# A change to a kernel

A Trainium2 kernel in raw Bass. Each change is traced through the code before it is run; then its result is given, and at the end why.

## The inputs

From the reference program:

~~~python
D_MODEL = 2048
BATCH = 1
SEQ = 256
DEPTH = 2
N_HEADS = 32
HEAD_DIM = 64
SWA_KV_HEADS = 4
SWA_WINDOW = 128
Q_BLOCK = 128
NSA_KV_HEADS = 4
CMP_LEN = 32
CMP_STRIDE = 16
CMP_HIDDEN = 512
SEL_LEN = 64
SEL_TOPK = 16
NSA_WINDOW = 512
D_FF = 5632
CONV_WIDTH = 3
RMS_EPS = 1e-6
MASK_VALUE = -1e30
FORCE_VALUE = 1e30
N_MIXERS = 2
N_SWA_LAYERS = (DEPTH + 1) // 2
N_NSA_LAYERS = DEPTH // 2
SWA_IN = N_HEADS * HEAD_DIM + 2 * SWA_KV_HEADS * HEAD_DIM
NSA_IN = N_HEADS * HEAD_DIM + 6 * NSA_KV_HEADS * HEAD_DIM + 3 * N_HEADS
F32 = jnp.float32
kernel_name = 'hybrid_swa_sink_nsa_convffn'
_drawn_inputs = setup_inputs
def setup_inputs(seed: int = 0) -> dict:
    key = jax.random.key(seed)
    ks = iter(jax.random.split(key, 32))
    def rnd(shape, scale):
        return jax.random.normal(next(ks), shape, jnp.float32) * scale
    HD = N_HEADS * HEAD_DIM
    return {
        'x': rnd((BATCH, SEQ, D_MODEL), 1.0),
        'norm_g': 1.0 + rnd((DEPTH, 4, D_MODEL), 0.02),
        'swa_w_in': rnd((N_SWA_LAYERS, D_MODEL, SWA_IN), D_MODEL ** -0.5),
        'swa_b_in': rnd((N_SWA_LAYERS, SWA_IN), 0.02),
        'swa_sinks': rnd((N_SWA_LAYERS, N_HEADS), 0.5),
        'swa_w_o': rnd((N_SWA_LAYERS, HD, D_MODEL), HD ** -0.5),
        'swa_b_o': rnd((N_SWA_LAYERS, D_MODEL), 0.02),
        'nsa_w_in': rnd((N_NSA_LAYERS, D_MODEL, NSA_IN), D_MODEL ** -0.5),
        'nsa_cmp_pe': rnd((N_NSA_LAYERS, 2, CMP_LEN, HEAD_DIM), 0.1),
        'nsa_cmp_w1': rnd((N_NSA_LAYERS, 2, CMP_LEN * HEAD_DIM, CMP_HIDDEN), (CMP_LEN * HEAD_DIM) ** -0.5),
        'nsa_cmp_b1': rnd((N_NSA_LAYERS, 2, CMP_HIDDEN), 0.02),
        'nsa_cmp_w2': rnd((N_NSA_LAYERS, 2, CMP_HIDDEN, HEAD_DIM), CMP_HIDDEN ** -0.5),
        'nsa_cmp_b2': rnd((N_NSA_LAYERS, 2, HEAD_DIM), 0.02),
        'nsa_w_o': rnd((N_NSA_LAYERS, HD, D_MODEL), HD ** -0.5),
        'ffn_w_gate': rnd((DEPTH, D_MODEL, D_FF), D_MODEL ** -0.5),
        'ffn_w_up': rnd((DEPTH, D_MODEL, D_FF), D_MODEL ** -0.5),
        'ffn_conv_w': rnd((DEPTH, CONV_WIDTH, D_FF), CONV_WIDTH ** -0.5),
        'ffn_conv_b': rnd((DEPTH, D_FF), 0.02),
        'ffn_w_down': rnd((DEPTH, D_FF, D_MODEL), D_FF ** -0.5),
    }
def setup_inputs(seed=0):
    import zlib
    import numpy as np
    out = dict(_drawn_inputs(seed))
    spreads = {}
    factors = {'nsa_cmp_b1': 6.862, 'nsa_cmp_b2': 4.131, 'ffn_conv_b': 3.557}
    for name, (base, spread) in spreads.items():
        noise = np.random.default_rng([zlib.crc32(name.encode()), seed]).standard_normal(out[name].shape)
        drawn = base * np.exp(spread * noise) if base else spread * noise
        out[name] = jnp.asarray(drawn.astype(out[name].dtype))
    for name, factor in factors.items():
        out[name] = (out[name] * factor).astype(out[name].dtype)
    return out
~~~

## The kernel

This version passes the check below. Parts that the changes do not touch are left out, as marked.

~~~python
from contextlib import ExitStack
import numpy as np
import concourse.bass as bass
from concourse import mybir
F32 = mybir.dt.float32
F32R = mybir.dt.float32r
ALU = mybir.AluOpType
ACT = mybir.ActivationFunctionType
P = 128
S = 256
D = 2048
F = 5632
HD = 64
NH = 32
GROUPS = 4
HPG = NH // GROUPS
KT = D // P
FT = F // P
UNIT = 512
UT = UNIT // P
NF = F // UNIT
CK = 2
# ... lines 23 to 36 left out
KV0, Q0, O0, FF0, DN0 = 0, 1, 5, 9, 31
KC1, KS1, KW1, WK1, WV1, Q1, O1, FF1, DN1 = 35, 36, 37, 38, 39, 40, 44, 48, 70
# ... lines 39 to 44 left out
X_BANKS = 3
BLOCKS = 16
LAG = 2
FIRST_SLOT = 3
COMPRESSED, COMPRESSED_TURNED = -1, -2
LAST_SLOT = 47
PAIR_ORDER = [(0, c) for c in range(5)] + [(1, 0), (0, 5)] + [(1, c) for c in range(1, 6)] + [(0, 6), (0, 7), (1, 6), (1, 7)]
PARTS = [(0, 0), (0, 1), (1, 0), (1, 1)]
HELD = 3
# ... lines 54 to 59 stand in the diff
def first_chunk(u):
    longer = min(max(u - DN0, 0), 4) + min(max(u - DN1, 0), 4)
    return CH * u + (CHF - CH) * longer
CHUNKS = first_chunk(UNITS)
MIXED_AT = first_chunk(KS1)
def used_up(u, c=CH - 1):
    return MIXED_AT + MIXED.index((u, c)) + 1
def freed_by(u, c=CH - 1):
    return MIXED.index((u, c)) + RING
def end_of(u):
    return first_chunk(u) + 14 if u in (O0, O1) else first_chunk(u + 1)
# ... lines 71 to 131 left out
def build_program(nc, x, gains, stream, b_in, b_o, sinks, conv, pe, b1, w2, b2k, b2v, w_gates, out):
    with ExitStack() as ctx:
# ... lines 134 to 137 left out
        sets = [ctx.enter_context(nc.psum_tensor(f"set{i}", [P, UT, 512], F32)) for i in range(2)]
# ... lines 139 to 141 left out
        norm_banks = [sets[0], sets[1], sets[0], sets[1], sets[1]]
# ... lines 143 to 177 left out
        with ExitStack() as c:
            hs = sb("hs", [KT, 2 * S], F32R, c)
# ... lines 180 to 256 left out
        hi_ready, lo_ready, chunk_used = sem("hi_ready"), sem("lo_ready"), sem("chunk_used")
        raw_first, hi_first, lo_first = sem("raw_first"), sem("hi_first"), sem("lo_first")
        h_hi_first, h_first = sem("h_hi_first"), sem("h_first")
        half_ready, evacuated = sem("half_ready"), sem("evacuated")
# ... lines 261 to 269 left out
        x_ready, x_turned, h_hi_ready, h_ready = sem("x_ready"), sem("x_turned"), sem("h_hi_ready"), sem("h_ready")
# ... lines 271 to 278 left out
        total_ready, recip_ready, probs_ready = sem("total_ready"), sem("recip_ready"), sem("probs_ready")
# ... lines 280 to 296 left out
        stacked = sem("stacked")
        summed, ffn_scaled = sem("summed"), sem("ffn_scaled")
        passed_dve, passed_pool = sem("passed_dve"), sem("passed_pool")
        out_ready, out_done = sem("out_ready"), sem("out_done")
        diag_part = sem("diag_part")
        N_CONST = 9
        def items_before(layer, g=0):
            return (0 if layer == 0 else GROUPS * HPG) + g * len(attention_items(layer))
# ... lines 305 to 314 stand in the diff
            return c + 1 if n == 0 else CH + (CH - CK) * (n - 1) + c - CK + 1
        def x_count(n, c):
            return (CH - CK) * (n - 1) + c - CK + 1
        def group_pair(layer, m):
            return divmod(m, len(attention_pairs(layer)))
        def pair_heads(layer, m):
            return attention_pairs(layer)[group_pair(layer, m)[1]]
        def pair_item(layer, m):
            return attention_items(layer)[pair_heads(layer, m)[0]]
        def item(layer, m, h):
            g, n = group_pair(layer, m)
# ... lines 326 to 328 left out
        def scaled_item(layer, m, h):
            g, n = group_pair(layer, m)
            return item(layer, m, h) if layer == 0 else item(layer, m, h) - (g + 1)
# ... lines 332 to 343 left out
        def set_of(u):
            if u in (KV0, KC1):
# ... lines 346 to 348 left out
            base = next(b for b in (DN1, FF1, O1, DN0, FF0, O0) if u >= b)
# ... lines 350 to 408 left out
        def _(pool):
# ... lines 410 to 477 left out
            def stack_pair(g, p):
                pool.wait_ge(turned_low, g + 1)
                if g > 0:
                    pool.wait_ge(o_ready, items_through(1, block_pairs(4 * (g - 1) + p)[1]))
                own = slice(p * PAIR_ROWS, (p + 1) * PAIR_ROWS)
                for k, part in enumerate((0, 1, 0)):
                    nc.gpsimd.tensor_copy(stack_c[k * PAIR_ROWS:(k + 1) * PAIR_ROWS, p, :],
                                          turned_c[own, part, :]).then_inc(stacked, 1)
                    pool.wait_ge(stacked, 3 * (UT * g + p) + k + 1)
            for layer in range(2):
                if layer == 1:
                    pool.wait_ge(chunk_used, first_chunk(KC1))
                    nc.gpsimd.memset(blocks[0][:, :, :, GROUPS * NC:HD].bitcast(F32), 0.0).then_inc(pads_ready, 1)
# ... lines 491 to 496 stand in the diff
                    pool.wait_ge(vc_rep_ready, 1)
                    mask_values()
                def normalize(m):
                    i, kind = pair_item(layer, m)
                    g = group_pair(layer, m)[0]
                    if kind == "cmp":
                        return
                    b, n = block_of(layer, m)
# ... lines 505 to 507 left out
                    for h, s in enumerate(pair_heads(layer, m)):
                        i, kind = attention_items(layer)[s]
                        if kind == "swa":
# ... lines 511 to 514 left out
                            nc.gpsimd.tensor_scalar(e[:, P:S], e[:, P:S], recip[:, n, h, 1:2], 1.0, ALU.mult,
                                                    ALU.mult).then_inc(probs_ready, 1)
# ... lines 517 to 522 left out
                        ins.then_inc(probs_ready, 1)
# ... lines 524 to 529 left out
                def next_bias(m):
                    g = group_pair(layer, m)[0]
                    if g == GROUPS - 1:
                        return
                    for h, s in enumerate(pair_heads(layer, m)):
                        i, kind = attention_items(layer)[s]
                        if kind == "sel":
                            continue
                        pool.wait_ge(scores_read, item(layer, m, h) + 1)
                        pool.sem_inc(passed_pool, 1)
# ... lines 540 to 554 stand in the diff
                ff = FF0 if layer == 0 else FF1
                pool.wait_ge(chunk_used, first_chunk(ff))
                nc.gpsimd.tensor_copy(cw[:].rearrange("p a b -> p (a b)"), conv_sb[:, layer, 0, :]).then_inc(cw_ready, 1)
                with pool.Fori(1, NF) as f:
                    pool.wait_ge(conv_step, f * 3 + layer * 3 * NF)
                    nc.gpsimd.tensor_copy(cw[:].rearrange("p a b -> p (a b)"),
                                          conv_sb[:, layer, f, :]).then_inc(cw_ready, 1)
        @block.tensor
        def _(pe):
            mm = nc.tensor.matmul
            def chunk(c, last_c, g, slot, u, rhs, width, kt0, at, tile_before=None, spread=0):
                w = width
                for j in range(CK):
                    first, final = c == 0 and j == 0, c == last_c and j == CK - 1
                    r = rhs(kt0 + j)
                    def high(t):
                        cols = slice(j * UNIT + t * P, j * UNIT + (t + 1) * P)
                        return mm(sets[set_of(u)][:, t, 0:2 * w], whi[:, slot, cols], r, start=first, stop=final)
# ... lines 573 to 579 stand in the diff
                        for t in range(UT):
                            high(t)
                        pe.wait_ge(*((lo_first, 1) if c == 0 else (lo_ready, g + 1)))
                        for t in range(UT):
                            low(t)
                        if c == 0:
                            pe.wait_ge(h_ready, 1)
                            pe.wait_ge(lo_ready, 1)
                        continue
                    for t in range(UT + 1):
# ... lines 590 to 598 left out
                        if final:
                            if t < UT:
                                low(t)
                            if t > 0:
                                last = high(t - 1)
                        else:
                            if t < UT:
                                high(t)
                            if t > 0:
                                last = low(t - 1)
                last.then_inc(chunk_used, 1)
# ... lines 610 to 622 left out
            def token_chunk(u, k, source, c, g, tile_before=None):
# ... lines 624 to 644 left out
                ins.then_inc(chunk_used, 1)
# ... lines 646 to 653 left out
            def last_chunks(u, k, source, n, between):
                for t in range(TT):
                    for c in range(n - HELD, n):
# ... lines 657 to 671 left out
                        if t == 1:
                            ins.then_inc(chunk_used, 1)
# ... lines 674 to 680 left out
            def turn_x(n, c):
                if n == 0:
                    pe.wait_ge(x_in[c], 16)
                    if c >= X_BANKS:
                        pe.wait_ge(x_copied, c - X_BANKS + 1)
                else:
                    pe.wait_ge(x_ready, x_count(n, c))
                if n == 4 and c >= UT:
                    pe.wait_ge(out_ready, c - UT + 1)
                for kt in range(CK):
                    for t in range(TT):
                        if n == 0:
# ... lines 693 to 699 stand in the diff
            def turn_part(n, c, t):
                pe.wait_ge(x_part, 4 * (n - 1) + CK * t + c + 1)
                for kt in range(CK):
                    ins = nc.tensor.transpose(turned_part(n, c, kt, t), x_sb[:, c, t, kt * P:(kt + 1) * P],
                                              ident[:])
                ins.then_inc(x_part_turned, 1)
            def between_norm(n):
                def between(t, c, j):
                    if (t, c, j) == (1, -1, 0):
                        turn_part(n, 0, 0)
                    if (t, c, j) == (1, -1, 1 if n == 1 else 0):
                        turn_part(n, 1, 0)
# ... lines 712 to 722 left out
            def first_chunks(n, u):
# ... lines 724 to 729 left out
                def high(c, j, tile, t):
                    return mm(tokens(sets[set_of(u)][:, tile, :], t), whi[:, (g + c) % RING, cols(j, tile)],
                              tokens(hs[:, CK * c + j, :], t), start=(c, j, t) == (0, 0, 0), stop=False)
                def high_both(c, j, tile):
                    return mm(sets[set_of(u)][:, tile, :], whi[:, (g + c) % RING, cols(j, tile)], hs[:, CK * c + j, :],
                              start=False, stop=False)
                def low(c, j, tile):
                    return mm(sets[set_of(u)][:, tile, S:2 * S], wlo[:, (g + c) % RING, cols(j, tile)], hs[:, CK * c + j, 0:S],
                              start=False, stop=False)
                def first_tokens(tiles):
                    for c, j in early:
                        pe.wait_ge(h_part, part_count(n, c, j, 0))
                        pe.wait_ge(hi_ready, g + c + 1)
                        for tile in tiles:
                            if (c, j) == (0, 0) and set_of(u) == 0 and tile != 1:
                                pe.wait_ge(evacuated, UT * (u - 1) + (CK * (tile - 1) if tile else 0))
                            high(c, j, tile, 0)
                first_tokens((0, 1, 2))
# ... lines 748 to 761 stand in the diff
                        last = low(0, j, tile)
                last.then_inc(chunk_used, 1)
                turn_x(n, CK)
                for j in range(CK):
                    pe.wait_ge(h_part, part_count(n, 1, j, 1))
                    for tile in range(UT):
                        if (1, j) in early:
                            high(1, j, tile, 1)
# ... lines 770 to 775 left out
                last.then_inc(chunk_used, 1)
# ... lines 777 to 779 left out
            def spread_r(n):
                if n == 0:
                    pe.wait_ge(post_in, 32)
                    nc.tensor.transpose(norm_banks[0][0:5 * KT, UT - 1, S:S + P], post_sb[:].rearrange("p a b -> p (a b)"),
                                        ident[:])
                pe.wait_ge(diag_ready, n + 1)
                mm(norm_banks[n][:, UT - 1, 0:S], ones[:], diag[:].rearrange("p a b -> p (a b)"), start=True,
                   stop=True).then_inc(r_spread, 1)
            def q_chunk(u, c, g, banks, tile_before=None):
                slot = g % RING
                for j in range(CK):
                    kt = CK * c + j
                    r = hs[:, kt, :]
# ... lines 793 to 816 left out
                ins.then_inc(chunk_used, 1)
# ... lines 818 to 824 left out
            def attention(layer, host):
# ... lines 826 to 831 left out
                def scores(m, n):
                    i, kind = pair_item(layer, m)
                    g = group_pair(layer, m)[0]
# ... lines 835 to 861 left out
                def turn(m, h):
# ... lines 863 to 865 left out
                    if pair_item(layer, m)[1] == "cmp":
                        pe.wait_ge(cmp_probs, group_pair(layer, m)[0] + 1)
# ... lines 868 to 870 left out
                    else:
                        pe.wait_ge(probs_ready, scaled_item(layer, m, h) + 1)
# ... lines 873 to 877 left out
                def outputs(m, n):
                    i, kind = pair_item(layer, m)
                    g = group_pair(layer, m)[0]
# ... lines 881 to 914 left out
                def blocks_before(tile):
                    for b, k in scoring[tile]:
# ... lines 917 to 920 left out
                        if b < BLOCKS and k in (0, 2):
                            pairs = block_pairs(b)
                            last_group = group_pair(layer, pairs[0])[0] == GROUPS - 1
                            if last_group or k == 0:
                                scores(pairs[k // 2], k // 2)
                            if k == 0 and not last_group:
# ... lines 927 to 942 left out
            def compress_chunk(u, c, g):
                n = u - WK1
                if c == 0:
                    pe.wait_ge(block_ready, n + 1)
                    pe.wait_ge(pads_ready, n + 1)
                    pe.wait_ge(evacuated, UT * (KC1 + 1))
# ... lines 949 to 955 left out
                ins.then_inc(chunk_used, 1)
# ... lines 957 to 963 left out
            def gate_products(c):
                o = sets[1][0:96, 1, :]
                if c == 0:
                    pe.wait_ge(wg_ready, 1)
                    pe.wait_ge(evacuated, UT * (KC1 + 1))
                for kt in (CK * c, CK * c + 1):
                    mm(o, wg_split[:, kt, 0, :], hs[:, kt, :], start=kt == 0, stop=False)
                    ins = mm(o[:, S:2 * S], wg_split[:, kt, 1, :], hs[:, kt, 0:S], start=False, stop=kt == KT - 1)
# ... lines 972 to 1028 left out
            for layer in range(2):
                q0, o0, ff, dn = ((Q0, O0, FF0, DN0), (Q1, O1, FF1, DN1))[layer]
                n = 2 * layer
                if layer == 0:
# ... lines 1033 to 1036 left out
                    unit(KV0, hs, waits=h_waits(n))
                else:
                    first_chunks(n, KC1)
                    unit(KC1, hs, waits=h_waits(n), done=CK)
# ... lines 1041 to 1058 left out
                unit(ff, hs, waits=h_waits(n), done=CK)
                spread_r(n)
                unit(ff + 1, hs, spread=n)
                with pe.Fori(0, NF - 1) as f:
                    for u in (ff + 2, ff + 3):
                        unit(u, hs, lp=(f, 2 * CH, 2 * UT))
# ... lines 1065 to 1090 left out
        def _(act):
            A = nc.scalar.activation
            def split(g0, more=0, turn=0):
                slot = g0 % RING
                act.wait_ge(raw_in[slot], turn + 16 * (g0 // RING + 1))
                if g0 >= RING:
                    act.wait_ge(chunk_used, more + (g0 - RING + 1))
                A(whi[:, slot, :], raw[:, slot, :], ACT.Copy).then_inc(hi_ready, 1)
            def loop_terms(lp):
                return (lp[0] * lp[1], lp[0] * (lp[1] // RING * 16), lp[0] * lp[2]) if lp else (0, 0, 0)
            def unit_first_half(u, lp=None, bias_of=None, scale=1.0, width=S, by_tile=False):
                more, _, more_e = loop_terms(lp)
                act.wait_ge(chunk_used, more + (first_chunk(u) + CH))
                st = set_of(u)
                if bias_of is None:
                    if scale == 1.0 and not by_tile:
                        A(half[:, st, :, 0:width], sets[st][:, :, 0:width], ACT.Copy).then_inc(half_ready, UT)
                    else:
                        for t in range(UT):
                            A(half[:, st, t, :], sets[st][:, t, 0:S], ACT.Copy, scale=scale).then_inc(half_ready, 1)
                else:
                    for t in range(UT):
                        A(half[:, st, t, :], sets[st][:, t, 0:S], ACT.Identity, bias=bias_of(t),
# ... lines 1114 to 1126 left out
            def load_sqrt():
                A(spare[:], eps[:], ACT.Sqrt)
            def take_root(k):
                act.wait_ge(total_sq, k + 1)
                A(root[:], sq_total[:], ACT.Sqrt, bias=eps[:], scale=1.0 / D).then_inc(root_ready, 1)
            def square_x(n, q):
                if n > 0 and q == 0:
                    act.wait_ge(x_part, 4 * n)
                elif n > 0:
                    act.wait_ge(x_ready, x_count(n, CK * q + 1))
                else:
                    act.wait_ge(x_copied, CK * (q + 1))
                for t in range(TT):
                    if q > 0:
                        act.wait_ge(x_squared, 8 * n + 2 * (q - 1) + t + 1)
                    elif n > 0:
                        act.wait_ge(y_squared, 8 * n - 1 + t)
                    A(unread[:, t, :].rearrange("p (a f) -> p a f", a=CK), x_sb[:, q * CK:(q + 1) * CK, t, :], ACT.Square,
                      accum_out=sq_x[:, t, q:q + 1]).then_inc(x_squared, 1)
            def high_of_part(n, gain, c, kt, t):
                k = CK * c + kt
                if kt == 0:
                    act.wait_ge(x_part_turned, 4 * (n - 1) + CK * t + c + 1)
                A(hs[:, k, t * P:(t + 1) * P], turned_part(n, c, kt, t), ACT.Copy,
                  scale=g_sb[:, gain, k:k + 1]).then_inc(h_hi_part, 1)
# ... lines 1152 to 1158 stand in the diff
                act.wait_ge(x_in[c], 16)
                for kt in range(CK):
                    k = c * CK + kt
                    ins = A(hs[:, k, 0:S], xT[:, k, :], ACT.Copy, scale=g_sb[:, 0, k:k + 1])
                    if k == 0:
                        ins.then_inc(h_hi_first, 1)
                ins.then_inc(h_hi_ready, 1)
            def bias_kv(which):
                act.wait_ge(summed, which + 1)
                t = (k_raw, v_raw)[which]
                for f in range(2):
                    b = 16 + 2 * which + f
                    A(t[:, 0, f, :], t[:, 0, f, :], ACT.Identity, bias=b_in_sb[:, b:b + 1]).then_inc(kv_biased, 1)
            def split_first():
                for j in range(CK):
                    act.wait_ge((raw_first, raw_in[0])[j], 16)
                    A(whi[:, 0, j * UNIT:(j + 1) * UNIT], raw[:, 0, j * UNIT:(j + 1) * UNIT],
                      ACT.Copy).then_inc((hi_first, hi_ready)[j], 1)
            def first_norm():
# ... lines 1178 to 1181 left out
                for c in range(CH):
# ... lines 1183 to 1187 left out
                    if c in (4, 6):
                        square_x(0, c // 2 - 2)
                split(first_chunk(Q0))
                square_x(0, 2)
                split(first_chunk(Q0) + 1)
                square_x(0, 3)
                take_root(0)
                split(first_chunk(Q0) + 2)
                unit_first_half(KV0)
# ... lines 1197 to 1201 left out
            def prenorm(n, gain, u):
                g0 = first_chunk(u)
                split(g0 + 1)
                for c, kt in PARTS[:3]:
                    high_of_part(n, gain, c, kt, 0)
                if n > 1:
                    high_of_part(n, gain, 1, 1, 0)
                y_evac(u - 1, n - 1, 3, (1,))()
                if n == 1:
                    act.wait_ge(h_part, part_count(n, 1, 0, 0))
                    high_of_part(n, gain, 1, 1, 0)
                for c, kt in PARTS:
                    high_of_part(n, gain, c, kt, 1)
                split(g0 + 2)
                for c in range(CK, CH):
# ... lines 1217 to 1226 stand in the diff
                    for t in tiles:
                        act.wait_ge(y_first if t == 0 else chunk_used, 4 * n + k + 1 if t == 0 else end_of(u))
                        src = sets[0][:, CK * (k % 2) + t, :]
                        if biased:
                            act.wait_ge(evacuated, UT * u + CK * (t + 1))
                            src = y[:, CK * k:CK * (k + 1), t, :]
                        if k > 0:
                            act.wait_ge(y_squared, 8 * n + 2 * (k - 1) + t + 1)
# ... lines 1235 to 1237 left out
                        A(dst, src, ACT.Square, accum_out=sq_y[:, t, k:k + 1]).then_inc(y_squared, 1)
                        if k == 3:
                            act.wait_ge(y_squared, 8 * n + 7 + t)
                            act.wait_ge(y_part_ready, n + 1)
                            A(root[:, t:t + 1], sq_y[:, t, 3:4], ACT.Sqrt, bias=y_part[:, t:t + 1],
                              scale=1.0 / D).then_inc(y_root, 1)
                return evac
            def attention(layer, host):
# ... lines 1246 to 1249 left out
                def copy_turned(m, h):
                    act.wait_ge(probs_turned, item(layer, m, h) + 1)
                    if pair_item(layer, m)[1] == "cmp":
                        if m > 0:
                            act.wait_ge(stacked, 3 * UT * group_pair(layer, m)[0])
                        A(scored_c[:], ps_turned[:, 0:S], ACT.Copy)
                        A(turned_c[:, 0, :], ps_turned[:, 0:S], ACT.Copy).then_inc(turned_copied, 1)
# ... lines 1257 to 1263 left out
                    A(turned[:, n, h, 0:wide], ps_turned[:, 0:wide], ACT.Copy).then_inc(turned_copied, 1)
                def copy_scores(m):
                    g = group_pair(layer, m)[0]
# ... lines 1267 to 1269 left out
                    A(scored_c[:], ps_scores[0][1][:, 0:S], ACT.Copy).then_inc(cmp_copied, 1)
                def exponents(m, h):
                    g, n = group_pair(layer, m)
                    i, kind = attention_items(layer)[attention_pairs(layer)[n][h]]
                    if kind == "cmp":
                        act.wait_ge(cmp_step, g * 6 + 3)
                        A(probs_c[:], probs_c[:], ACT.Exp, scale=-1.0).then_inc(exp_ready, 1)
# ... lines 1277 to 1280 left out
                    for t in range(TT):
                        cols = slice(ends[t], ends[t + 1])
                        ins = A(probs[:, pair_block % 2, b, h, cols], scored[:, b, h, cols], ACT.Exp, bias=neg_max[:, b, h, t:t + 1],
                                scale=-1.0, accum_out=sums[:, b, h, t:t + 1])
                    if kind == "swa":
                        ins = A(sink_e[:, b, h, :], neg_max[:, b, h, :], ACT.Exp,
                                bias=sinks_sb[:, g * HPG + i:g * HPG + i + 1])
                    ins.then_inc(exp_ready, 1)
                def pair_high(m):
                    g = group_pair(layer, m)[0]
                    p = pair_item(layer, m)[0] // 2
                    act.wait_ge(o_ready, items_through(layer, m))
                    A(os_[:, g * 4 + p, 0:S], ps_o[:, 0:S], ACT.Copy).then_inc(o_hi_ready, 1)
                def twin_high(m):
                    act.wait_ge(o_ready, items_through(layer, m + 1))
                    A(os_[:, m:m + 2, 0:S], ps_o[:].rearrange("p (a s) -> p a s", a=2), ACT.Copy).then_inc(o_hi_ready, 2)
# ... lines 1297 to 1339 left out
            for layer in range(2):
                q0, o0, ff, dn = ((Q0, O0, FF0, DN0), (Q1, O1, FF1, DN1))[layer]
                if layer == 0:
                    first_norm()
                else:
                    prenorm(2, 4, KC1)
                    def kc_evac():
# ... lines 1347 to 1350 left out
                        unit_first_half(KC1)
                    unit(KC1, kc_evac, done=CH)
                def block_high(n):
                    act.wait_ge(block_built, n + 1)
                    A(blocks[n][:, :, 0, 0:GROUPS * NC], block_f[:], ACT.Copy).then_inc(block_hi, 1)
                def gate_weights_high():
                    act.wait_ge(late_in, 64)
                    A(wg_split[:, :, 0, :], wg_raw[:], ACT.Copy).then_inc(wg_hi, 1)
                def copy_z(n):
                    act.wait_ge(chunk_used, used_up(WK1 + n))
# ... lines 1361 to 1364 left out
                    A(z_sb[:], sets[1][:, 3 * n, :], ACT.Copy).then_inc(z_ready, 1)
                def copy_gates():
                    act.wait_ge(gate_dot, 1)
                    A(gate_t[0:96, :], sets[1][0:96, 1, 0:S], ACT.Copy).then_inc(gate_half, 1)
                def hidden_units():
                    act.wait_ge(z_folded, 2)
                    for n in range(2):
                        for t in range(UT):
                            at_t = n * S + t * HD
                            ins = A(cmp_h[:, n, t, :], sets[1][:, 2, at_t:at_t + GROUPS * NC],
                                    ACT.Gelu_apprx_tanh, bias=b1_sb[:, n, t:t + 1])
                    ins.then_inc(cmp_h_ready, 1)
                def copy_values():
                    for w in range(2):
                        act.wait_ge(v_turned, 2 + w)
                        A(v_nat[:, w].rearrange("p a b -> p (a b)"), sets[1][:, 1 - w, :], ACT.Copy).then_inc(v_ready, 1)
                def after_values():
                    if layer == 0:
                        act.wait_ge(v_turned, 1)
                        A(v_nat[:, 0].rearrange("p a b -> p (a b)"), sets[1][:, 0, :], ACT.Copy).then_inc(v_ready, 1)
# ... lines 1385 to 1387 left out
                    A(gates[:].rearrange("p a b -> p (a b)"), ps_turned[:, S:S + TT * 96], ACT.Exp,
                      scale=-1.0).then_inc(gate_exp, 1)
                    act.wait_ge(cmp_made, 1)
                    for par in range(2):
                        hp = slice(par * HD, (par + 1) * HD)
                        ins = A(kc_all[hp].rearrange("p (g a n) -> p g a n", g=GROUPS, a=2)[:, :, par, 0:NC],
# ... lines 1394 to 1397 left out
                    A(vc_all[0:GROUPS * NC, :], ps_o[0:GROUPS * NC, 0:HD], ACT.Copy).then_inc(vc_ready, 1)
                def q_bias(u):
                    if layer == 1:
                        return
                    for t in range(UT):
                        act.wait_ge(prepared, 2)
                        act.wait_ge(q_scaled, UT * (u - Q0) + t + 1)
                        A(qg[:, t, :], qg[:, t, :], ACT.Identity,
                          bias=b_q[:, UT * (u - Q0) + t:UT * (u - Q0) + t + 1]).then_inc(evacuated, 1)
                def copy_repeated():
                    act.wait_ge(vc_rep_done, 1)
                    A(vc_rep[:, 0, :], sets[1][:, 0, 0:GROUPS * HD], ACT.Copy).then_inc(vc_rep_hi, 1)
# ... lines 1410 to 1445 left out
                act.wait_ge(chunk_used, first_chunk(o0))
# ... lines 1447 to 1455 left out
                def ffn_pair(ff, lp, f, first=False):
# ... lines 1457 to 1462 left out
                    A(gate[:], gate[:], ACT.Silu).then_inc(gate_ready, 1)
# ... lines 1464 to 1468 left out
                    A(hid[:, bass.ds(f * UT, UT), 0:S], gate[:], ACT.Copy).then_inc(hid_hi, 1)
# ... lines 1470 to 1472 left out
                act.wait_ge(chunk_used, first_chunk(dn))
# ... lines 1474 to 1477 left out
            for c in range(CH):
                act.wait_ge(x_turned, rest_count(4, c + CK))
                for part in [slice(0, CK)] if c < CH - 1 else [slice(0, 1), slice(1, 2)]:
                    A(out_f[:, c * CK + part.start:c * CK + part.stop, :],
                      norm_banks[4][:, c % UT, part.start * S:part.stop * S].rearrange("p (a s) -> p a s", s=S),
                      ACT.Copy).then_inc(out_ready, 1)
        @block.vector
        def _(dve):
            V = nc.vector
            def split(g0, more=0):
                slot = g0 % RING
                dve.wait_ge(hi_ready, more + (g0 + 1))
                V.tensor_tensor(wlo[:, slot, :], raw[:, slot, :], whi[:, slot, :].bitcast(F32),
                                ALU.subtract).then_inc(lo_ready, 1)
# ... lines 1492 to 1532 left out
                V.reciprocal(r_token[:, t:t + 1], root[:, t:t + 1]).then_inc(y_inverse, 1)
                dve.wait_ge(y_inverse, TT * n + t + 1)
            def low_of_part(n, gain, c, kt, t):
                k = CK * c + kt
                dve.wait_ge(h_hi_part, part_count(n, c, kt if (n, c, t) == (1, 1, 0) or (c, t) == (0, 1) else 1, t))
                V.scalar_tensor_tensor(hs[:, k, S + t * P:S + (t + 1) * P], turned_part(n, c, kt, t),
                                       g_sb[:, gain, k:k + 1], hs[:, k, t * P:(t + 1) * P].bitcast(F32),
                                       ALU.mult, ALU.subtract).then_inc(h_part, 1)
            def low_of_h(n, gain, c):
# ... lines 1542 to 1548 stand in the diff
            def make_diag():
                for t in range(TT):
                    ins = V.tensor_scalar(diag[:, t, :], ident[:], r_token[:, t:t + 1], None, ALU.mult)
                ins.then_inc(diag_ready, 1)
            def low_of_x(c):
                for kt in range(CK):
                    k = c * CK + kt
                    dve.wait_ge(*((h_hi_first, 1) if k == 0 else (h_hi_ready, c + 1)))
                    ins = V.scalar_tensor_tensor(hs[:, k, S:2 * S], xT[:, k, :], g_sb[:, 0, k:k + 1],
                                                 hs[:, k, 0:S].bitcast(F32), ALU.mult, ALU.subtract)
# ... lines 1559 to 1561 left out
            def copy_x(c):
                dve.wait_ge(x_turned, c + 1)
                V.tensor_copy(x_sb[:, c].rearrange("p t f -> p (t f)"), norm_banks[0][:, c % X_BANKS, :]).then_inc(x_copied, 1)
# ... lines 1565 to 1570 left out
            def first_norm():
# ... lines 1572 to 1587 left out
                add_halves(KV0, lambda t: (k_raw if t < 2 else v_raw)[:, 0, t % 2, :])
                split(first_chunk(Q0) + RING - 1)
            def after_q0_split(c):
                if c == RING:
                    spread_to_rnorm(0)
                if c == RING + 1:
                    times_r(KV0, k_raw[:, 0], 1)
                if c == RING + 2:
                    times_r(KV0, v_raw[:, 0], 2)
# ... lines 1597 to 1608 left out
            def bias_y(u, n, k, t):
                bias_row = bo_rows[:, k * UNIT:(k + 1) * UNIT].rearrange("p (a f) -> p a f", a=CK)
                dve.wait_ge(y_first if t == 0 else chunk_used, 4 * n + k + 1 if t == 0 else end_of(u))
# ... lines 1612 to 1614 left out
            def scale_y(u, n, k, t):
                cols = slice(k * UNIT, (k + 1) * UNIT)
                gain = gain_rows[:, cols].rearrange("p (a f) -> p a f", a=CK)
                part = y[:, CK * k:CK * (k + 1), t, :]
                dve.wait_ge(y_squared, 8 * n + 2 * k + t + 1)
                if O0 <= u < O0 + 4:
                    V.tensor_tensor(part, part, gain, ALU.mult).then_inc(y_scaled, 1)
                    return
                V.tensor_tensor(part, sets[0][:, CK * (k % 2) + t, :].rearrange("p (a f) -> p a f", a=CK), gain,
                                ALU.mult).then_inc(evacuated, CK)
            def y_evac(u, n, k):
                def evac():
# ... lines 1627 to 1635 left out
                    for t in range(TT if k < 3 else 1):
                        scale_y(u, n, k, t)
# ... lines 1638 to 1640 left out
            def add_y(lo, hi, done, by, tiles=(0, 1)):
                for t in tiles:
                    ins = V.scalar_tensor_tensor(x_sb[:, lo:hi, t, :], y[:, lo:hi, t, :], r_token[:, t:t + 1],
                                                 x_sb[:, lo:hi, t, :], ALU.mult, ALU.add)
                if done is not None:
                    ins.then_inc(done, by)
            def last_norm(n, u_last):
                dve.wait_ge(evacuated, UT * u_last + CK)
# ... lines 1649 to 1653 left out
                ins.then_inc(x_ready, 1)
                for c in range(3, CH):
                    add_y(c, c + 1, x_ready, 1)
                    if c == 4:
                        scale_y(u_last, n, 3, 1)
                        dve.wait_ge(evacuated, UT * (u_last + 1))
            def norms(n, u_last, gain, u):
                g0 = first_chunk(u)
                biased = n == 0
                if biased:
                    bias_y(u_last, n, 3, 0)
                    dve.wait_ge(y_scaled, 6)
                else:
                    dve.wait_ge(evacuated, UT * u_last)
                inverse_of_y(n, 0)
                for c in range(CK):
                    add_y(c, c + 1, x_part, 1, (0,))
                scale_y(u_last, n, 3, 0)
                add_y(2, 4, None, 0, (0,))
                for c, kt in PARTS[:2]:
                    low_of_part(n + 1, gain, c, kt, 0)
                if biased:
# ... lines 1676 to 1704 stand in the diff
                low_of_h(n + 1, gain, 5)
                split(g0 + 5)
# ... lines 1707 to 1717 stand in the diff
                    V.tensor_copy(post_rows[0:5 * KT, :], norm_banks[0][0:5 * KT, UT - 1, S:S + P]).then_inc(rows_turned, 1)
                V.tensor_copy(rnorm[:], norm_banks[n][:, UT - 1, 0:S]).then_inc(rnorm_ready, 1)
                dve.wait_ge(rnorm_ready, n + 1)
            def times_r(u, t, k):
                dve.wait_ge(evacuated, UT * (u + 1))
                V.tensor_tensor(t, t, row_of_r(t.shape[1]), ALU.mult).then_inc(summed, 1)
                dve.wait_ge(summed, k)
            def attention(layer, host):
# ... lines 1726 to 1729 left out
                def add_bias(m, h):
                    g, n = group_pair(layer, m)
# ... lines 1732 to 1758 left out
                def reciprocals(m):
                    g = group_pair(layer, m)[0]
# ... lines 1761 to 1776 left out
                    if layer == 1 and pair_block > 0:
                        dve.wait_ge(probs_ready, scaled_item(layer, block_pairs(pair_block - 1)[b], -1) + 1)
                    if layer == 0 and m >= 2:
                        dve.wait_ge(probs_ready, scaled_item(layer, m - 2, -1) + 1)
# ... lines 1781 to 1791 left out
                def pair_low(m):
                    g = group_pair(layer, m)[0]
# ... lines 1794 to 1832 left out
            def attention_unit(u, evac, step):
                g0 = first_chunk(u)
                for tile in range(CH * UT):
                    step(tile)
                    if u < KC1 and tile == CH * UT - 2:
# ... lines 1838 to 1840 left out
                if u > KC1:
# ... lines 1842 to 1871 left out
            for layer in range(2):
                q0, o0, ff, dn = ((Q0, O0, FF0, DN0), (Q1, O1, FF1, DN1))[layer]
                if layer == 0:
                    first_norm()
                else:
                    def kc_evac():
                        spread_to_rnorm(2)
                        add_halves(KC1, lambda t: kc_raw[:, t // 2, t % 2, :])
                    unit(KC1, kc_evac, done=CH)
                    times_r(KC1, kc_raw[:].rearrange("p a b s -> p (a b) s"), 3)
# ... lines 1882 to 1890 left out
                def read_kv(n):
                    dve.wait_ge(chunk_used, used_up((KS1, KW1)[n]))
# ... lines 1893 to 1911 left out
                def q_evac(u, halves=(0, 1)):
                    g = u - q0
                    for half_unit in halves:
                        if half_unit == 0:
                            dve.wait_ge(q_first, GROUPS * layer + g + 1)
                        else:
                            dve.wait_ge(chunk_used, first_chunk(u) + CH)
# ... lines 1919 to 2009 left out
                if layer == 0:
                    norms(n + 1, dn + 3, 4, KC1)
# ... lines 2012 to 2025 left out
    for layer in range(2):
# ... lines 2027 to 2061 left out
~~~

## The check

Each version is built for the chip and then run in the instruction-level simulator with its race detector on. The run must end, and the outputs must be finite and agree with the reference within bounds. A version can fail by a data race, a semaphore race, a deadlock, NaN or inf, wrong values, a read of memory that it has not written, or a refusal by the build. The simulator fills memory that was never written with NaN and refuses most reads of bytes that still belong to an earlier tile.

## Change 1, to the kernel above

~~~diff
--- before.py
+++ after.py
@@ -54,6 +54,8 @@
 PAIR_ROWS = 2 * NP
 STACK_ROWS = 3 * PAIR_ROWS
 STACK_AFTER = {3: (0,), 5: (1,), 7: (2, 3)}
+LAST_STACK_BEFORE = {3: (0,), 5: (1,), 7: (2,)}
+LAST_STACK_AFTER = {7: (3,)}
 BLOCK_SPLITS = (8, 10, 12, 14)
 FIRST_PRODUCTS = 10
 OUT_PARTS = [(0, 4, 2), (4, 8, 4), (8, 12, 6), (12, 14, 7), (14, 15, 8), (15, 16, 9)]
@@ -305,10 +307,10 @@
         def bias_before(layer):
             return 0 if layer == 0 else HPG + 3 * HPG
         def turned_part(n, c, kt, t):
-            b = c if t == 0 or c == 1 else (2, 0)[kt]
+            b = c if t == 0 else (2, 0)[kt] if c == 0 else 3 if n == 1 else 1
             return norm_banks[n][:, b, t * S + kt * P:t * S + (kt + 1) * P]
-        def turn_bank(c):
-            return 3 if c == CK else (c + 1) % CK
+        def turn_bank(n, c):
+            return 3 if c == CK and n > 1 else 1 if c == CK else (c + 1) % CK
         def part_count(n, c, kt, t):
             return 8 * (n - 1) + 4 * t + CK * c + kt + 1
         def rest_count(n, c):
@@ -491,6 +493,8 @@
                     nc.gpsimd.memset(blocks[1][:, :, :, GROUPS * NC:HD].bitcast(F32), 0.0).then_inc(pads_ready, 1)
                 else:
                     pool.wait_ge(chunk_used, 2)
+                if layer == 1:
+                    pool.wait_ge(chunk_used, end_of(KC1))
                 bias_tables(layer)
                 if layer == 1:
                     pool.wait_ge(gates_ready, 1)
@@ -540,15 +544,21 @@
                         t = bias_c[:].rearrange("p a b n -> p (a b n)") if kind == "cmp" else bias[:, i, :]
                         nc.gpsimd.tensor_scalar(t, t, 0.25, 1.0, ALU.mult, ALU.mult).then_inc(bias_ready, 1)
                 for m in range(PAIRS[layer]):
+                    g, r = group_pair(layer, m)
+                    last_group = layer == 1 and g == GROUPS - 1
+                    if last_group and r in LAST_STACK_BEFORE:
+                        pool.wait_ge(probs_ready, scaled_item(layer, m - 1, -1) + 1)
+                        for p in LAST_STACK_BEFORE[r]:
+                            stack_pair(g, p)
                     normalize(m)
                     next_bias(m)
                     if layer == 0 and m > 0:
                         mask_turned(m - 1)
                     if layer == 1:
-                        g, r = group_pair(layer, m)
-                        if r in STACK_AFTER:
+                        after = LAST_STACK_AFTER if last_group else STACK_AFTER
+                        if r in after:
                             pool.wait_ge(probs_ready, scaled_item(layer, m, -1) + 1)
-                        for p in STACK_AFTER.get(r, ()):
+                        for p in after.get(r, ()):
                             stack_pair(g, p)
                 if layer == 0:
                     mask_turned(PAIRS[0] - 1)
@@ -573,7 +583,7 @@
                     def low(t):
                         cols = slice(j * UNIT + t * P, j * UNIT + (t + 1) * P)
                         return mm(sets[set_of(u)][:, t, w:2 * w], wlo[:, slot, cols], r[:, 0:w], start=False, stop=False)
-                    if u == KV0 and j == 0 and c < last_c:
+                    if (u == KV0 and j == 0 and c < last_c) or (u in (FF0, KC1, FF1) and j == 0 and c in (2, 3)):
                         if c == 0:
                             pe.wait_ge(h_first, 1)
                         pe.wait_ge(*((hi_first, 1) if c == 0 else (hi_ready, g + 1)))
@@ -693,7 +703,7 @@
                             o = norm_banks[n][:, c % X_BANKS, t * S + kt * P:t * S + (kt + 1) * P]
                             src = xT[:, c * CK + kt, t * P:(t + 1) * P]
                         else:
-                            o = norm_banks[n][:, c % UT if n == 4 else turn_bank(c), kt * S + t * P:kt * S + (t + 1) * P]
+                            o = norm_banks[n][:, c % UT if n == 4 else turn_bank(n, c), kt * S + t * P:kt * S + (t + 1) * P]
                             src = x_sb[:, c, t, kt * P:(kt + 1) * P]
                         ins = nc.tensor.transpose(o, src, ident[:])
                 ins.then_inc(x_turned, 1)
@@ -748,14 +758,15 @@
                 if n < 3:
                     first_tokens((3,))
                 turn_part(n, 0, 1)
+                turn_part(n, 1, 1)
                 for j in range(CK):
                     pe.wait_ge(h_part, part_count(n, 0, j, 1))
-                    for tile in range(UT):
-                        if n == 3 and (j, tile) == (0, 3):
-                            first_tokens((3,))
+                    for tile in range(UT if n < 3 else UT - 1):
                         high(0, j, tile, 1)
-                    if j == 0:
-                        turn_part(n, 1, 1)
+                if n == 3:
+                    first_tokens((3,))
+                    for j in range(CK):
+                        high(0, j, 3, 1)
                 pe.wait_ge(lo_ready, g + 1)
                 for j in range(CK):
                     for tile in range(UT):
@@ -1152,7 +1163,7 @@
             def high_of_h(n, gain, c):
                 act.wait_ge(x_turned, rest_count(n, c))
                 for kt in range(CK):
-                    ins = A(hs[:, c * CK + kt, 0:S], norm_banks[n][:, turn_bank(c), kt * S:(kt + 1) * S], ACT.Copy,
+                    ins = A(hs[:, c * CK + kt, 0:S], norm_banks[n][:, turn_bank(n, c), kt * S:(kt + 1) * S], ACT.Copy,
                             scale=g_sb[:, gain, c * CK + kt:c * CK + kt + 1])
                 ins.then_inc(h_hi_ready, 1)
             def high_of_x(c):
@@ -1217,10 +1228,9 @@
                     high_of_h(n, gain, c)
                     if c <= 6:
                         split(g0 + c + 1)
-                    if c <= 5:
-                        square_x(n, c - 2)
-                    if c == 6:
-                        take_root(n)
+                    if 3 <= c <= 6:
+                        square_x(n, c - 3)
+                take_root(n)
             def y_evac(u, n, k, tiles=(0, 1)):
                 biased = O0 <= u < O0 + 4
                 def evac():
@@ -1542,7 +1552,7 @@
                 dve.wait_ge(h_hi_ready, rest_count(n, c))
                 for kt in range(CK):
                     k = c * CK + kt
-                    ins = V.scalar_tensor_tensor(hs[:, k, S:2 * S], norm_banks[n][:, turn_bank(c), kt * S:(kt + 1) * S],
+                    ins = V.scalar_tensor_tensor(hs[:, k, S:2 * S], norm_banks[n][:, turn_bank(n, c), kt * S:(kt + 1) * S],
                                                  g_sb[:, gain, k:k + 1], hs[:, k, 0:S].bitcast(F32),
                                                  ALU.mult, ALU.subtract)
                 ins.then_inc(h_ready, 1)
@@ -1676,29 +1686,30 @@
                     bias_y(u_last, n, 3, 1)
                 for c, kt in PARTS[2:3] if biased else PARTS[2:]:
                     low_of_part(n + 1, gain, c, kt, 0)
+                add_y(4, 6, None, 0, (0,))
                 inverse_of_y(n, 1)
                 for c in range(CK):
                     add_y(c, c + 1, x_part, 1, (1,))
                 if biased:
                     low_of_part(n + 1, gain, 1, 1, 0)
-                scale_y(u_last, n, 3, 1)
                 for c, kt in PARTS[:2]:
                     low_of_part(n + 1, gain, c, kt, 1)
                 add_y(2, 3, x_ready, 1, (1,))
+                scale_y(u_last, n, 3, 1)
                 for c, kt in PARTS[2:]:
                     low_of_part(n + 1, gain, c, kt, 1)
                 split(g0 + 1)
-                low_of_h(n + 1, gain, 2)
                 if biased:
                     dve.wait_ge(y_scaled, 8)
                 else:
                     dve.wait_ge(evacuated, UT * (u_last + 1))
                 add_y(3, 4, x_ready, 1, (1,))
+                low_of_h(n + 1, gain, 2)
                 split(g0 + 2)
+                add_y(4, 5, x_ready, 1, (1,))
                 low_of_h(n + 1, gain, 3)
-                add_y(4, 5, x_ready, 1)
                 split(g0 + 3)
-                add_y(5, 6, x_ready, 1)
+                add_y(5, 6, x_ready, 1, (1,))
                 low_of_h(n + 1, gain, 4)
                 split(g0 + 4)
                 add_y(6, 7, x_ready, 1)
@@ -1707,11 +1718,11 @@
                 add_y(7, 8, x_ready, 1)
                 low_of_h(n + 1, gain, 6)
                 split(g0 + 6)
+                split(g0 + 7)
+                low_of_h(n + 1, gain, 7)
                 token_sum(sq_x, x_squared, 8 * (n + 2))
-                split(g0 + 7)
                 token_inverse(n + 1)
                 make_diag()
-                low_of_h(n + 1, gain, 7)
             def spread_to_rnorm(n):
                 dve.wait_ge(r_spread, n + 1)
                 if n == 0:
~~~

### Trace

1. Hunks in order.
- Two constants, `LAST_STACK_BEFORE` and `LAST_STACK_AFTER`.
- `turned_part` picks new PSUM banks for c=1, t=1. `turn_bank` gains `n`.
- Pool waits for `end_of(KC1)` before `bias_tables(1)`.
- Pool issues `stack_pair` earlier in the last group.
- `chunk` uses the high-then-low form for FF0, KC1, FF1 at j=0, c=2,3.
- `turn_x`, `high_of_h` and `low_of_h` pass `n`.
- `first_chunks` moves `turn_part(n, 1, 1)` ahead of the highs and regroups tile 3 for n=3.
- `prenorm` shifts `square_x` by one chunk and puts `take_root` after c=7.
- `norms` splits `add_y(4, 6)` by token tile, moves `scale_y(u_last, n, 3, 1)` below `add_y(2, 3, x_ready, ...)`, and reorders `low_of_h` and `split`.

2. Pool stacking. `stack_pair` waits on its own count `3 * (UT * g + p) + k + 1`, so p must run 0,1,2,3. In the last group r=3 gives 0, r=5 gives 1, r=7 gives 2 before and 3 after. The count stays monotone. The added wait names the probabilities of pair m-1, which were issued before it. Nothing in the printed code makes `turned_low` wait for a later normalize; the omitted lines of `outputs` are not guessed at.

3. Pool wait `chunk_used >= end_of(KC1)`. Both `pads_ready` increments of Pool are already issued, and unit KC1 on PE waits for x, h and weights. No printed wait of KC1 needs `bias_tables`. No cycle shows.

4. `chunk`, new branch. For c=2, j=0 it waits `hi_ready >= g+1`, issues four highs, waits `lo_ready >= g+1`, then four lows. `first` is false since c is not 0, and `final` is false. The j=1 pass still reaches the `last.then_inc(chunk_used, 1)` ending. Each tile still gets its high before its low, so the accumulation order within a tile does not change.

5. Banks for n=1 (`norm_banks[1]` is sets[1]). Part (1, t=1) goes to bank 3 and `turn_x(1, 2)` to bank 1. Do readers of bank 1, part (1, t=0), finish first? PE has waited for `h_part >= part_count(1, 0, 1, 1)` = 6. The Vector order is PARTS[:2] t=0, (1,0,0), (1,1,0), then PARTS[:2] t=1, so count 4 is the last bank 1 reader. Count 6 covers it, and its `h_hi_part` wait covers ScalarE's reads.

6. Earlier `turn_part(n, 1, 1)`. For n=2 it writes bank 1, columns 256 to 511, after `x_part >= 4+2+1+1` = 8. On Vector that increment comes from `add_y(1, 2, x_part, 1, (1,))`, issued after `PARTS[2:]` at t=0. VectorE is strict FIFO and that increment fires when its own op completes, so the bank 1 reads of t=0 are over. For n=1 the part (1,1,0) is read after that increment, and there bank 3 is used instead. No collision in either case.

7. n=3, tile 3. `first_tokens((3,))` waits `evacuated >= UT * (u - 1) + 4`, which needs `scale_y(..., 3, 1)`. That now sits after `low_of_part(…, 0, kt, 1)`, which needs `turn_part(n, 0, 1)`, issued by PE earlier. So PE gets its count and no cycle forms. The turned banks of n=3 are in sets[1], while `scale_y` reads sets[0].

8. n=2 (`norm_banks[2]` is sets[0]). Here the turned data and the last down-projection result share a set. `norms(1, DN0+3, 4, KC1)` calls `scale_y(u_last, 1, 3, 1)`. The unit is not in O0..O0+3, so it reads `sets[0][:, CK * (k % 2) + t, :]` = bank 2*1+1 = 3, all 512 columns. Who overwrites that bank? `turn_x(2, CK)` writes `turn_bank(2, 2)`: c == CK and n > 1 gives 3, so sets[0] bank 3.

Which waits stand before that write? `turn_x` has `pe.wait_ge(x_ready, x_count(n, c))`, with 6*(2-1)+2-2+1 = 7. The first norm gave 6, from c=2..7. The seventh is `add_y(2, 3, x_ready, 1, (1,))` in this norm. In the new order Vector runs:
- `low_of_part` for PARTS[:2], t=1 (`h_part` 13 and 14);
- `add_y(2, 3, x_ready, 1, (1,))` (`x_ready` 7);
- `scale_y(u_last, 1, 3, 1)` (the read of bank 3);
- `low_of_part` for PARTS[2:], t=1 (`h_part` 15 and 16).

PE before `turn_x(2, 2)` waits for `part_count(2, 0, j, 1)` = 8+4+0+j+1, that is 13 and 14. Both come before the read.

9. Could another wait close it? `lo_ready >= g+1` is for chunk g0. The printed splits of `norms` begin with `split(g0 + 1)`, after `scale_y`, so the g0 split belongs to earlier code and says nothing about the read. The `evacuated` wait in `first_tokens` applies only when `set_of(u) == 0`; KC1 accumulates while sets[0] holds turned banks, and `turn_part` in sets[0] runs between its matmuls, so its set is the other one. The wait for `part_count(n, 1, j, 1)` = 15 would cover `scale_y`, but it stands after `turn_x(n, CK)`.

The head of `first_chunks` is left out. A wait there for the full `evacuated` count would block `turn_part(n, 0, 1)`, which Vector needs before reaching the moved `scale_y`; that would be a cycle rather than an order. The printed lines carry no ordering.

10. ScalarE's square of that bank is ordered: `inverse_of_y(n, 1)` needs the root taken after it. Only VectorE's multiply is exposed. Its increment of `evacuated` is not waited on by PE before the transposes. By the Trainium skill's PSUM page, a TensorE write and a VectorE read in one bank and quadrant at once are a collision, and engines are independent without a semaphore. If PE came first, y would also be wrong, but the detector needs only the missing order. The old placement, before `add_y(2, 3, x_ready, ...)`, had closed this.

11. Remaining places. `square_x(n, 3)` at c=6 waits `x_count(n, 7)`, from `add_y(7, 8)`, which needs highs and splits through g0+5, issued earlier on ScalarE. `take_root` waits for `token_sum`, which follows `low_of_h(7)`, whose high is already issued. The `x_ready` total stays six per norm. `add_y(4, 6)` for t=0 touches y from k=2, scaled earlier. These hold.

12. Weighing. The one fault found is sets[0] bank 3 at n=2: the VectorE read in `scale_y(DN0+3, 1, 3, 1)` against the TensorE transposes of `turn_x(2, 2)`, with `x_ready` 7 released before the read. Wrong values would need PE to overtake in time, which is less sure. The forecast is a data race.

Verdict before the run: it fails with a data race (chance of passing: 6 in 100).

### Result

The version failed with a data race.

~~~text
PsumBankConflict: PSUM bank conflict (core 0): PE WRITE(set0) and the earlier DVE READ(set0) both use PSUM bank 3, partitions 0-31, and nothing orders them: the earlier instruction is DVE instruction #910 and engine PE is only synchronized with DVE instructions through #909.
Prior Instruction I-13395 : DVE TensorTensor out=[dt.float32@y_set+3328:[[4096, 128], [512, 2], [1, 256]]] in=[dt.float32@set0_set+1536:[[2048, 128], [1, 512]], dt.float32@gain_rows_set+1536:[[2048, 128], [1, 512]]] op=AluOpType.mult  update:S[evacuated]+=2
Current Instruction I-5125 :  PE Matmult wait:S[x_ready]>=7 out=[dt.float32@set0_set+1536:[[2048, 128], [1, 128]]] in=[dt.float32@ident_set:[[128, 128], [1, 128]], dt.float32@x_sb_set+1024:[[4096, 128], [1, 128]]] start_tensor_calc=True stop_tensor_calc=True is_transpose=True tile_size=(128, 128) tile_position=(0, 0) 
~~~

## Trying a fix

Steps 8 to 10 found this: DVE #910 is `scale_y(u_last, n, 3, 1)` reading `set0` bank 3, and `x_ready` 7 orders PE's transpose only through #909. For that wait to cover the multiply, the multiply must precede that increment; swapping the two calls supplies this without another semaphore.

~~~diff
--- before.py
+++ after.py
@@ -1695,6 +1695,6 @@
                 for c, kt in PARTS[:2]:
                     low_of_part(n + 1, gain, c, kt, 1)
+                scale_y(u_last, n, 3, 1)
                 add_y(2, 3, x_ready, 1, (1,))
-                scale_y(u_last, n, 3, 1)
                 for c, kt in PARTS[2:]:
                     low_of_part(n + 1, gain, c, kt, 1)
~~~

The seventh `x_ready` increment now follows the bank 3 read, so `turn_x(2, CK)` is ordered behind it. Counts stay equal, and the multiply still follows the first token-1 low parts. PE needs nothing from `turn_x` to release it, so no cycle appears. The later `turn_x` writes recount as ordered. The left-out lines around stacking and the new `chunk` branch could hide a second fault; a pass is likely. Chance of passing: 80 in 100.

The patched version passed the check.

The pass confirms that finishing the bank 3 multiply before `x_ready` 7 closes the conflict, and no second fault showed; the patched version was not run on a chip. The patch cures the fault. It gives up one reordering: chunk 2's turn waits for the multiply again, which still stands below the first token-1 low parts. A PE wait on `evacuated` before `turn_x(n, CK)` for n=2 is another place. No run tested the other hunks alone.

## Why change 1 failed

The rule that decides the case comes from the Trainium skill's PSUM page: a TensorE write and a VectorE read of one bank and quadrant need a semaphore between them. A count orders only what its engine had finished, or had waited for, before the increment. Before the change, the multiply stood ahead of the increment that `turn_x` waits for. By that page, an overlap on a chip raises `PSUM_COLLISION` and can give wrong data.

The trace in hindsight. The forecast was right, and step 8 decided it. The result bears out step 9 on the left-out head of `first_chunks`: no wait there orders the pair. Step 1 words the change of `turned_part` too widely: for c=1, t=1 only n=1 gets another bank, bank 3, while n=2 and n=3 keep bank 1. Recounted, and holding: 7 for `x_count(2, 2)`, 13 to 15 for `h_part`, 8 for `x_part`, and 4 and 6 in step 5. Step 9 inferred the set of KC1 with the deciding lines of `set_of` left out, and placed the g0 split in unseen code. Step 10 relied on the left-out wait of `inverse_of_y`. Step 2 left `outputs` open. The hunks cleared in steps 2 to 6 stand unchanged in the patched version, step 5's use of bank 1 for n=1 included. Step 7 argued with the moved `scale_y`; in the patched version it still follows the two low parts that step 7 names, so that argument carries over.

To carry over. When an access to a PSUM bank is moved below an instruction that increments a semaphore, list every engine that waits on that count, check which banks it reads or writes after the wait, and look for another wait that still orders the pair.
